# A change to a kernel

A Trainium2 kernel in raw Bass. Each change is traced through the code before it is run; then its result is given, and at the end why.

## The inputs

From the reference program:

~~~python
D_MODEL = 1024
BATCH = 1
SEQ = 1024
DEPTH = 1
DEC_BATCH = 8
DEC_SEQ = 8
PAST_LEN = 8192
PAGE_SIZE = 128
D_MIX = D_MODEL
POOL_WIDTH = D_MIX // 2
POOL_WINDOWS = (2, 4, 8, 16)
N_POOL_GROUPS = len(POOL_WINDOWS)
POOL_GROUP = POOL_WIDTH // N_POOL_GROUPS
POOL_BUF = max(POOL_WINDOWS) - 1
GLA_WIDTH = D_MIX - POOL_WIDTH
GLA_HEADS = 4
GLA_HEAD_V = GLA_WIDTH // GLA_HEADS
GLA_HEAD_K = GLA_HEAD_V // 2
GLA_KEY = GLA_HEADS * GLA_HEAD_K
GLA_GATE_RANK = 16
GLA_GATE_NORM = 16.0
GLA_CHUNK = 64
IN_SIZES = (POOL_WIDTH, GLA_KEY, GLA_KEY, GLA_WIDTH, GLA_GATE_RANK, GLA_WIDTH)
D_IN = sum(IN_SIZES)
D_FF = 2816
N_ADA = 9
EPS = 1e-6
kernel_name = "hymba_pool_gla_macaron_adaln_step"
_drawn_inputs = setup_inputs
def setup_inputs(seed: int = 0) -> dict:
    key = jax.random.key(seed)
    ks = jax.random.split(key, 24)
    def nrm(k, shape, scale=1.0):
        return jax.random.normal(k, shape, jnp.float32) * scale
    return {
        "x_prompt": nrm(ks[0], (BATCH, SEQ, D_MODEL)),
        "x_sample": nrm(ks[1], (DEC_BATCH, DEC_SEQ, D_MODEL)),
        "state_pool": nrm(ks[2], (DEPTH, DEC_BATCH, POOL_BUF, POOL_WIDTH)),
        "state_gla": nrm(ks[3], (DEPTH, DEC_BATCH, GLA_HEADS, GLA_HEAD_K, GLA_HEAD_V), 0.5),
        "c_prompt": nrm(ks[4], (BATCH, D_MODEL)),
        "c_sample": nrm(ks[5], (DEC_BATCH, D_MODEL)),
        "ln_ffn1": 1.0 + nrm(ks[6], (DEPTH, D_MODEL), 0.05),
        "ln_mix": 1.0 + nrm(ks[7], (DEPTH, D_MODEL), 0.05),
        "ln_ffn2": 1.0 + nrm(ks[8], (DEPTH, D_MODEL), 0.05),
        "w_ada": nrm(ks[9], (DEPTH, D_MODEL, N_ADA * D_MODEL), 0.5 * D_MODEL ** -0.5),
        "b_ada": nrm(ks[10], (DEPTH, N_ADA * D_MODEL), 0.01),
        "w_ffn1_up": nrm(ks[11], (DEPTH, D_MODEL, 2 * D_FF), D_MODEL ** -0.5),
        "w_ffn1_down": nrm(ks[12], (DEPTH, D_FF, D_MODEL), D_FF ** -0.5),
        "w_in": nrm(ks[13], (DEPTH, D_MODEL, D_IN), D_MODEL ** -0.5),
        "w_gk2": nrm(ks[14], (DEPTH, GLA_GATE_RANK, GLA_KEY), GLA_GATE_RANK ** -0.5),
        "b_gk2": nrm(ks[15], (DEPTH, GLA_KEY), 0.1),
        "w_pool": nrm(ks[16], (DEPTH, N_POOL_GROUPS, POOL_GROUP, POOL_GROUP), POOL_GROUP ** -0.5),
        "pool_scale": 1.0 + nrm(ks[17], (DEPTH, POOL_WIDTH), 0.1),
        "gla_norm": 1.0 + nrm(ks[18], (DEPTH, GLA_HEAD_V), 0.05),
        "w_out": nrm(ks[19], (DEPTH, D_MIX, D_MODEL), D_MIX ** -0.5),
        "w_ffn2_up": nrm(ks[20], (DEPTH, D_MODEL, 2 * D_FF), D_MODEL ** -0.5),
        "w_ffn2_down": nrm(ks[21], (DEPTH, D_FF, D_MODEL), D_FF ** -0.5),
        "ln_final": 1.0 + nrm(ks[22], (D_MODEL,), 0.05),
    }
def setup_inputs(seed=0):
    import zlib
    import numpy as np
    out = dict(_drawn_inputs(seed))
    spreads = {}
    factors = {'ln_ffn1': 5.772, 'ln_ffn2': 8.0, 'pool_scale': 9.245, 'gla_norm': 25.813}
    for name, (base, spread) in spreads.items():
        noise = np.random.default_rng([zlib.crc32(name.encode()), seed]).standard_normal(out[name].shape)
        drawn = base * np.exp(spread * noise) if base else spread * noise
        out[name] = __import__('jax').numpy.asarray(drawn.astype(out[name].dtype))
    for name, factor in factors.items():
        out[name] = (out[name] * factor).astype(out[name].dtype)
    return out
~~~

## The kernel

This version passes the check below. Parts that the changes do not touch are left out, as marked.

~~~python
from contextlib import ExitStack
import numpy as np
import concourse.bass as bass
from concourse import mybir
F32 = mybir.dt.float32
F32R = mybir.dt.float32r
U32 = mybir.dt.uint32
ALU = mybir.AluOpType
ACT = mybir.ActivationFunctionType
P = 128
D = 1024
KT = D // P
SEQ = 1024
NSEQ, TSEQ = 8, 8
NS = NSEQ * TSEQ
TOK = SEQ + NS
F = 2816
NF = F // P
FB = 2
NB = NF // FB
CH0 = (0, 384, 768)
CHN = (384, 384, 320)
NC = 3
CMAX = 384
LASTP = CHN[2] - NS
HEADS, DK, DV = 4, 64, 128
GC = 64
PW = (2, 4, 8, 16)
HALO = 15
EW = HALO + LASTP + NSEQ * (HALO + TSEQ)
SB = HALO + LASTP
SW = HALO + TSEQ
EPS = 1e-6
NADA = 9
AU = 512
NAU = NADA * D // AU
AU_FIRST = NAU - NB
V_U, V_Q, V_K, V_V, V_GLR, V_OG = 0, 512, 768, 1024, 1536, 1552
PROJ = ([("glr", 0, V_GLR)] + [("k", j, V_K + P * j) for j in range(2)] + [("q", j, V_Q + P * j) for j in range(2)]
        + [("v", j, V_V + P * j) for j in range(4)] + [("og", j, V_OG + P * j) for j in range(4)]
        + [("u", j, V_U + P * j) for j in range(4)])
NPROJ = len(PROJ)
WSTART = 5
UNITS = []
# ... lines 45 to 49 left out
NU = len(UNITS)
_w = [[("p", _c, 3), ("p", _c, 4)] + [("w", _c - 1, _k) for _k in range(7)] for _c in range(NC)]
_p = [("p", 0, _u) for _u in range(9)]
NORMS = {4: (1, _p[:4], _p[4], _p[5:]), 5: (2, _w[1][:4], _w[1][4], _w[1][5:]), 6: (0, _w[2][:4], _w[2][4], _w[2][5:]),
         7: (1, [("p", 2, 5), ("p", 2, 6)], ("p", 2, 7), [("p", 2, _u) for _u in range(8, 12)])}
LAST_NORM = (4, 5, 7)
CORE = {10: "K0", 11: "U0", 12: "O0 K1", 13: "U1 Q0", 14: "O1 K2", 15: "U2 Q1", 16: "O2"}
IDX = {(kind, j): i for i, (kind, j, _) in enumerate(PROJ)}
RING = 3
W_F1, W_MIX, W_F2 = 0, NB * 6, NB * 6 + NU
NWS = 3
NX = 9
LATE = (0, 3, 6, KT)
PAIRS = (3, 3, 2)
R_BADA, R_LN1, R_LNM, R_LN2, R_BGK, R_PS, R_GN, R_END = 0, 72, 80, 88, 96, 98, 102, 103
C_ID, C_RM, C_RATIO, C_CM, C_SM, C_SEQ, C_SEL, C_END = 0, 128, 576, 636, 700, 764, 772, 782
def constants():
    c = np.zeros((P, C_END), np.float32)
    c[:, C_ID:C_ID + P] = np.eye(P)
    c[:, C_RM:C_RM + CMAX] = (np.arange(CMAX) % GC != 0)
    c[:, C_RM + CMAX:C_RM + CMAX + NS] = (np.arange(NS) % TSEQ != 0)
# ... lines 71 to 79 left out
    def __init__(self, eng, sem):
        self.eng, self.sem, self.n, self.base, self.start = eng, sem, 0, None, 0
    def loop(self, i, per):
        self.base, self.start, self.per = i * per, self.n, per
    def end_loop(self, trips):
        assert self.n - self.start == self.per, (self.n - self.start, self.per)
        self.n = self.start + self.per * trips
        self.base = None
    def __call__(self, ins):
        self.n += 1
        ins.then_inc(self.sem, 1)
        self.eng.wait_ge(self.sem, self.n if self.base is None else self.base + self.n)
def program(nc, i, o):
    es = ExitStack()
    def sem(name):
        return es.enter_context(nc.semaphore(name))
    def sb(name, shape, dt=F32, ctx=es):
        return ctx.enter_context(nc.sbuf_tensor(name, shape, dt))
    with es:
        xT = sb("xT", [P, KT, TOK])
# ... lines 100 to 104 left out
        tmp = sb("tmp", [P, 8 * CMAX])
# ... lines 106 to 109 left out
        coef = sb("coef", [P, 3, KT, 9])
        def tb(k):
            return tmp[:, k * CMAX:(k + 1) * CMAX]
        with ExitStack() as ffn:
            wh = sb("wh", [P, 6, 1024], F32R, ffn)
            wl = sb("wl", [P, 6, 1024], F32R, ffn)
# ... lines 116 to 121 left out
            with ExitStack() as last:
                lnf = sb("lnf", [P, D], F32, last)
                rsf = sb("rsf", [P, 9, 8], F32, last)
        with ExitStack() as start:
            xin = sb("xin", [P, NX // 3, D], F32, start)
            vin = sb("vin", [R_END, P], F32, start)
            cin = sb("cin", [9, D], F32, start)
            ai2 = sb("ai2", [P, AU_FIRST - 4, KT, AU], F32, start)
        with ExitStack() as end:
            yst = sb("yst", [P, 2, D], F32, end)
        with ExitStack() as mix:
            qs = sb("qs", [P, 2, CMAX], F32, mix)
            ks = sb("ks", [P, 2, CMAX], F32, mix)
            bs = sb("bs", [P, 2, CMAX], F32, mix)
            t1 = sb("t1", [P, 2, CMAX], F32, mix)
            vs = sb("vs", [P, 3, 512], F32, mix)
            og = sb("og", [P, 4, CMAX], F32, mix)
            E = sb("E", [P, 4, EW], F32, mix)
            attS = sb("attS", [P, 4, P], F32, mix)
            S = sb("S", [P, 3, 2, DV], F32, mix)
# ... lines 142 to 146 left out
            TA = sb("TA", [P, EW], F32, mix)
            TB = sb("TB", [P, EW], F32, mix)
# ... lines 149 to 156 left out
        ps = [es.enter_context(nc.psum_tensor(f"bank{b}", [P, 512], F32)) for b in range(8)]
# ... lines 158 to 169 left out
        s_xacc = [sem("residual1"), sem("residual2")]
# ... lines 171 to 178 left out
        m_win = sem("window_sum"); m_p = sem("pooled"); m_z = sem("z_product"); m_zh = sem("z_high"); m_zs = sem("z_split")
        m_ut = sem("u_turned"); m_uc = sem("u_rows_copied"); m_ust = sem("u_rows_stored")
        m_init = sem("mix_zeroed")
        g_kd = sem("keys_copied"); g_at = sem("keys_turned_and_scores"); g_am = sem("scores_masked")
        g_u = sem("state_update"); g_s = sem("state_ready"); g_o = sem("gla_out"); g_sq = sem("gla_square")
        g_ss = sem("gla_sum"); g_y = sem("gla_rsqrt"); g_w = sem("gla_scaled"); g_f = sem("gla_gated"); g_hi = sem("gla_high"); g_lo = sem("gla_split")
        g_kx = sem("masked_keys"); g_su = sem("sample_update"); g_s0 = sem("sample_state")
        m_x = sem("mix_residual"); m_st = sem("states_stored")
        s_ft = sem("final_turned"); s_fsq = sem("final_squares"); s_fl = sem("final_mean"); s_fy = sem("final_rsqrt"); s_fo = sem("final_scaled")
        s_out = [sem("y_stored0"), sem("y_stored1")]; s_lnf = sem("ln_final_loaded"); s_cp = sem("pool_rows_passed")
        block = es.enter_context(nc.Block())
        ident = cst[:, C_ID:C_ID + P]
        def sample_rows(g):
            return E[:, g, SB:SB + NSEQ * SW].rearrange("p (s w) -> p s w", w=SW)
        def sample_u(g):
            return sample_rows(g)[:, :, HALO:SW]
        def seqs(ap):
            return ap.rearrange("p (s t) -> p s t", t=TSEQ)
        def norm_bank(q):
            return ps[7] if q >= 3 else ps[4 + q]
        def x_rows(t):
            if t < 3:
                return xin[:, t, :]
            return ws[:, t - 3, :] if t < 6 else tmp[:, D * (t - 6):D * (t - 5)]
        def square(q, k):
            return tb((6 if q < 3 else 0) + k % 2)
        def cols(w, c0):
            return w[:, c0:c0 + P].rearrange("(k p) n -> p k n", p=P)
        def unit_of(u, first):
            return (u % FB, u // FB) if first else divmod(u, NC)
        def ada_unit(u):
            return i["w_ada"][:, AU * u:AU * (u + 1)].rearrange("(k p) n -> p k n", p=P)
        @block.sync
        def _(sp):
            sp.dma_start(cst[:, :], i["const"]).then_inc(s_cst, 16)
# ... lines 214 to 218 left out
            def load_w(n, slot, src):
                if not isinstance(n, int) or n >= NWS:
                    sp.wait_ge(s_wsp, n - NWS + 1)
                sp.dma_start(ws[:, slot, :].rearrange("p (k n) -> p k n", n=P) if len(src.shape) == 3 else ws[:, slot, :],
                             src).then_inc(s_ws[slot], 16)
            def load_ada(n, slot, src):
                if not isinstance(n, int) or n >= 2:
                    sp.wait_ge(s_apc, n - 1)
                sp.dma_start(aws[:, slot, :], src).then_inc(s_aw[slot], 16)
            def ffn_tiles(up, down, base, b, adas=None):
# ... lines 229 to 235 left out
                for t, src in enumerate(srcs):
                    load_w(b * 6 + (base + t), (base + t) % NWS, src)
                    if adas == "start" and t == NWS - 1:
                        for u in range(4, AU_FIRST):
                            sp.dma_start(ai2[:, u - 4, :, :], ada_unit(u)).then_inc(s_ai[u], 16)
                        sp.dma_start(o["pool_s"][0, :, 0:HALO - TSEQ, :], i["state_pool"][0, :, TSEQ:HALO, :]).then_inc(s_cp, 16)
                if adas is not None:
                    for k in range(KT):
# ... lines 244 to 249 left out
            for g, (kind, c, u) in enumerate(UNITS):
# ... lines 251 to 260 left out
                if g == 0:
                    sp.wait_ge(s_down[0], 24 * NB)
                    sp.wait_ge(s_act[0], 6 * NB)
                    sp.dma_start(wg[:, :], i["w_gk2"]).then_inc(m_ld, 16)
                    sp.dma_start(wp[:, :, :], i["w_pool"].rearrange("g p n -> p g n")).then_inc(m_ld, 16)
                    sp.dma_start(rows[0:NSEQ * HALO, :], i["state_pool"].rearrange("a b r d -> (a b r) d")).then_inc(m_ld, 16)
                    for j in range(2):
                        sp.dma_start(S0[:, j, :, :], i["state_gla"][0, :, 2 * j:2 * j + 2, :, :]
                                     .rearrange("s h d e -> (h d) s e")).then_inc(m_ld, 16)
            sp.wait_ge(g_s0, NSEQ)
            for j in range(2):
                sp.dma_start(o["gla_s"][0, :, 2 * j:2 * j + 2, :, :].rearrange("s h d e -> (h d) s e"),
                             S0[:, j, :, :]).then_inc(m_st, 16)
            sp.wait_ge(s_down[0], 24 * NB)
            ffn_tiles(i["w_ffn2_up"], i["w_ffn2_down"], W_F2, 0)
            with sp.Fori(1, NB) as b:
                ffn_tiles(i["w_ffn2_up"], i["w_ffn2_down"], W_F2, b)
            sp.dma_start(lnf[:, :], i["ln_final"].rearrange("(a d) -> a d", a=1).broadcast_to([P, D])).then_inc(s_lnf, 16)
            yp = o["y_p"][0].rearrange("(t p) d -> t p d", p=P)
            for t in range(9):
                sp.wait_ge(s_fo, t + 1)
                if t < 8:
                    sp.dma_start(yp[t], yst[:, t % 2, :]).then_inc(s_out[t % 2], 16)
                else:
                    sp.dma_start(o["y_s"].rearrange("b t d -> (b t) d"), yst[0:NS, t % 2, :]).then_inc(s_out[t % 2], 16)
            sp.wait_ge(s_out[0], 16 * 5)
            sp.wait_ge(s_out[1], 16 * 4)
            sp.wait_ge(m_ust, 32)
            sp.wait_ge(m_st, 64)
            sp.wait_ge(s_cp, 16)
        @block.tensor
        def _(pe):
            def split_product(out, w_hi, w_lo, x_hi, x_lo, depth):
                for k in range(depth):
                    for a, (l, r) in enumerate(((w_hi, x_hi), (w_hi, x_lo), (w_lo, x_hi))):
                        mm = pe.matmul(out, l(k), r(k), start=(k == 0 and a == 0), stop=(k == depth - 1 and a == 2))
                return mm
            def ada_rows(bank, k, w):
                q = k % 4
                return pe.matmul(bank[32 * q:32 * q + 32, :], csT[:, k, :], w, start=(k < 4), stop=(k >= 4))
            def ada_piece(n, k, slot):
                pe.wait_ge(s_aw[slot], n * 64 + 16 * (k // 2 + 1))
                ada_rows(ps[7], k, aws[:, slot, :]).then_inc(s_apc, 1)
            def ada_select(bank):
                for a in range(4):
                    mm = pe.matmul(bank[:, 10 * a:10 * a + 10], aev[:, P * a:P * (a + 1)], cst[:, C_SEL:C_SEL + 10],
                                   start=True, stop=True)
                mm.then_inc(s_asel, 1)
            def ones_sum(q, n):
                pe.wait_ge(n_add, KT * (q + 1))
                if q >= 4:
                    pe.wait_ge(n_v, q)
                pe.matmul(norm_bank(q)[:, 0:n], ones[:, :], tb(2)[:, 0:n], start=True, stop=True).then_inc(n_ss, 1)
            def ffn(which, base, b, q0, adas, first, last):
                whi = lambda s: (lambda k: wh[:, s, P * k:P * (k + 1)])
                wlo = lambda s: (lambda k: wl[:, s, P * k:P * (k + 1)])
                for u in range(3 * FB):
                    f, c = unit_of(u, first)
                    sl = slice(CH0[c], CH0[c] + CHN[c])
                    if first and f == 0:
                        pe.wait_ge(n_lo, KT * (q0 + c + 1))
                    if c == 0:
                        pe.wait_ge(s_wsp, b * 6 + (base + 2 * f + 2))
                    if not (first and u < 2):
                        pe.wait_ge(s_a[which], b * 6 + (u - 1))
                    for half in range(2):
                        bank = ps[2 * (u % 2) + half][:, 0:CHN[c]]
                        s = 2 * f + half
                        mm = split_product(bank, whi(s), wlo(s), lambda k: hh[:, k, sl], lambda k: hl[:, k, sl], KT)
                    mm.then_inc(s_up[which], 1)
                    if first and which == 1 and u == 0:
                        ones_sum(q0 + 2, CHN[2])
                    if adas:
                        if u < 4:
                            if u == 0:
                                pe.wait_ge(s_ada, b + AU_FIRST)
                            ada_piece(b, 2 * u, 0)
                            ada_piece(b, 2 * u + 1, 1)
                pe.wait_ge(s_wsp, b * 6 + (base + 6))
                for c in range(NC):
                    sl = slice(CH0[c], CH0[c] + CHN[c])
                    pe.wait_ge(s_act[which], b * 6 + (4 + c))
                    for m in range(KT):
                        n = KT * c + m
                        if not (first and n < 3):
                            pe.wait_ge(s_xacc[which], b * 24 + (n - 2))
                        split_product(ps[4 + n % 3][:, 0:CHN[c]], lambda k: wh[:, 4 + k, P * m:P * (m + 1)],
                                      lambda k: wl[:, 4 + k, P * m:P * (m + 1)], lambda k: ah[:, k, sl],
                                      lambda k: al[:, k, sl], FB).then_inc(s_down[which], 1)
                        if which == 1 and last and n == 20:
                            final_turn(2)
                    if adas and c == 0:
                        pe.wait_ge(s_aevc, b + (AU_FIRST + 1))
                        ada_select(ps[7])
                    if which == 0 and last and c == 1:
                        pe.wait_ge(s_ada, NAU)
                        ones_sum(3, CHN[0])
                    if which == 1 and last and c == 1:
                        final_turn(0)
                        final_turn(1)
            def final_turn(t):
                w = P if t < 8 else NS
                if t >= 2:
                    pe.wait_ge(s_fo, t - 1)
                else:
                    pe.wait_ge(s_a[1], 6 * NB)
                pe.wait_ge(s_xacc[1], 24 * (NB - 1) + KT * (t // 3 + 1))
                for k in range(KT):
                    mm = pe.transpose(ps[2 * (t % 2) + k // 4][0:w, P * (k % 4):P * (k % 4 + 1)], xT[:, k, P * t:P * t + w], ident)
                mm.then_inc(s_ft, 1)
            pe.wait_ge(s_cst, 16)
            for t in range(NX):
                pe.wait_ge(s_x[t], 16)
                n = P if t < 8 else NS
                for a in range(2):
                    bank = 2 + (2 * t + a) % 4
                    if 2 * t + a >= 4:
                        pe.wait_ge(s_trev, 2 * t + a - 3)
# ... lines 379 to 388 left out
            pe.wait_ge(s_ones, 1)
            pe.wait_ge(s_trev, 2 * NX)
            for u in range(AU_FIRST + 1):
                if u:
# ... lines 393 to 408 left out
            pe.wait_ge(s_ada, NAU)
            pe.wait_ge(s_xacc[0], 24 * NB)
            def unit(g):
                kind, c, u = UNITS[g]
                pe.wait_ge(s_wsp, W_MIX + g + 1)
                if g >= RING:
                    before, cb, ub = UNITS[g - RING]
                    if before == "p":
                        pe.wait_ge(m_ev, NPROJ * cb + ub + 1)
                    else:
                        pe.wait_ge(m_x, KT * cb + ub + 1)
                s, sl = g % 2, slice(CH0[c], CH0[c] + CHN[c])
                split_product(ps[g % RING][:, 0:CHN[c]], lambda k: mwh[:, s, P * k:P * (k + 1)], lambda k: mwl[:, s, P * k:P * (k + 1)],
                              lambda k: hh[:, k, sl], lambda k: hl[:, k, sl], KT).then_inc(m_unit, 1)
            def turn_v(c, h):
                pe.wait_ge(m_ev, NPROJ * c + IDX["v", h] + 1)
                v = 4 * c + h
                if v >= 2:
                    pe.wait_ge(m_vc, v - 1)
                if h < 2:
                    pe.wait_ge(m_gkr, 2 * (c + 1))
                for t in range(PAIRS[c] + (c == 2)):
                    w = NS if c == 2 and t == 2 else P
                    mm = pe.transpose(ps[5 + h % 2][0:w, P * t:P * (t + 1)], vtmp[:, P * t:P * t + w], ident)
                mm.then_inc(m_vt, 1)
# ... lines 434 to 450 left out
            def update(c, p):
                t = 3 * c + p
                pe.wait_ge(g_am, t + 1)
                pe.wait_ge(m_vc, 4 * (c + 1))
                for a in range(2):
                    for h in range(HEADS):
                        mm = pe.matmul(ps[3 + a][DK * (h % 2):DK * (h % 2) + DK, P * (1 + h // 2):P * (2 + h // 2)],
                                       kdT[GC * a:GC * (a + 1), DK * h:DK * (h + 1)],
                                       vs[GC * a:GC * (a + 1), p, DV * h:DV * (h + 1)], start=True, stop=True)
                    mm.then_inc(g_u, 1)
# ... lines 461 to 485 left out
            def square_sum(c, p):
                t = 3 * c + p
                w = NS if t == 8 else P
                pe.wait_ge(g_sq, t + 1)
                pe.wait_ge(n_v, LAST_NORM[c] + 1)
                if t:
                    pe.wait_ge(g_f, t)
                if c == 2:
                    pe.wait_ge(m_bufc, 1)
                pe.matmul(ps[7][:, 0:4 * w], ones[:, :], tmp[:, 0:4 * w], start=True, stop=True).then_inc(g_ss, 1)
# ... lines 496 to 521 left out
            def sample_update(s):
                pe.wait_ge(g_kx, s + 1)
                if s >= 2:
                    pe.wait_ge(g_s0, s - 1)
                else:
                    pe.wait_ge(m_zs, 12)
                for h in range(HEADS):
                    mm = pe.matmul(ps[3 + s % 2][DK * (h % 2):DK * (h % 2) + DK, P * (h // 2):P * (h // 2 + 1)],
                                   kx[:, 256 * (s % 2) + DK * h:256 * (s % 2) + DK * (h + 1)],
                                   vs[0:NS, 2, DV * h:DV * (h + 1)], start=True, stop=True)
                mm.then_inc(g_su, 1)
# ... lines 533 to 573 left out
                    p = int(stage[1])
                    if stage[0] == "K":
                        keys_scores(c, p)
                    elif stage[0] == "O":
                        output(c, p)
                    elif stage[0] == "Q":
                        square_sum(c, p)
                    elif 3 * c + p < 8:
                        update(c, p)
            pe.wait_ge(m_x, KT * NC)
            pe.wait_ge(g_s0, NSEQ)
            ffn(1, W_F2, 0, 6, False, True, False)
            with pe.Fori(1, NB - 1) as b:
                ffn(1, W_F2, b, 6, False, False, False)
            ffn(1, W_F2, NB - 1, 6, False, False, True)
            for t in range(3, 9):
                final_turn(t)
        @block.scalar
        def _(act):
            step = Steps(act, s_acts)
            def split_hi(n, slot, dst):
                if isinstance(n, int):
                    act.wait_ge(s_ws[slot], 16 * (n // NWS + 1))
                else:
                    act.wait_ge(s_ws[slot], n[0] * 32 + 16 * (n[1] // NWS + 1))
                act.activation(dst, ws[:, slot, :], ACT.Copy).then_inc(s_whi, 1)
            def norm_squares(q, c, k_from=0, k_to=KT):
                n = CHN[c]
                for k in range(k_from, k_to):
                    if k >= 2 or 0 < q < 3:
                        act.wait_ge(n_add, KT * q + k - 1)
                    elif q:
                        act.wait_ge(n_lo, KT * q)
                    act.activation(square(q, k)[:, 0:n], xT[:, k, CH0[c]:CH0[c] + n], ACT.Square).then_inc(n_sq, 1)
            def norm_rsqrt(q, c):
                n = CHN[c]
                act.wait_ge(n_ss, q + 1)
                if 0 < q < 3:
                    act.wait_ge(n_v, q)
                act.activation(tb(0)[:, 0:n], norm_bank(q)[:, 0:n], ACT.Ln, scale=1.0 / D, bias=EPS).then_inc(n_ln, 1)
                act.wait_ge(n_ln, q + 1)
                act.activation(tb(1)[:, 0:n], tb(0)[:, 0:n], ACT.Exp, scale=-0.5).then_inc(n_y, 1)
            def norm_high(q, c, k_from, k_to):
                n = CHN[c]
                sh = ada[:, (0, 3 * KT, 6 * KT)[q // 3]:(KT, 4 * KT, 7 * KT)[q // 3], :]
                m = n if c < 2 else LASTP
                for k in range(k_from, k_to):
                    act.wait_ge(n_yk, KT * q + k + 1)
                    ins = act.activation(hh[:, k, CH0[c]:CH0[c] + m], tb(3 + k % 2)[:, 0:m], ACT.Identity, bias=sh[:, k, 0:1])
                    if c == 2:
                        ins = act.activation(hh[:, k, SEQ:TOK], tb(3 + k % 2)[:, m:n], ACT.Copy)
                    ins.then_inc(n_hi, 1)
            def norm(q, c):
                norm_squares(q, c)
                norm_rsqrt(q, c)
                norm_high(q, c, 0, KT)
            def ffn(which, base, b, first, last):
                for u in range(3 * FB):
                    f, c = unit_of(u, first)
                    n = CHN[c]
                    act.wait_ge(s_up[which], b * 6 + (u + 1))
                    if not (first and u == 0):
                        act.wait_ge(s_a[which], b * 6 + u)
                    act.activation(tb(6)[:, 0:n], ps[2 * (u % 2)][:, 0:n], ACT.Silu).then_inc(s_silu[which], 1)
                    act.wait_ge(s_a[which], b * 6 + (u + 1))
                    act.activation(ah[:, f, CH0[c]:CH0[c] + n], tb(7)[:, 0:n], ACT.Copy).then_inc(s_ahi[which], 1)
                    if u == 0:
                        if not first:
                            act.wait_ge(s_down[which], b * 24)
                        for t in (4, 5):
                            split_hi((b, base + t) if not isinstance(b, int) else b * 6 + base + t, t % 3, wh[:, t, :])
                    if first and u == 0:
                        norm_rsqrt(6 * which + 2, 2)
                    if first and u < 3:
                        norm_high(6 * which + 2, 2, LATE[u], LATE[u + 1])
                    if u == (4 if first else 3) and not last:
                        for t in (0, 1):
                            split_hi((b, base + 6 + t) if not isinstance(b, int) else b * 6 + base + 6 + t, t % 3, wh[:, t, :])
                if not last:
                    for t in (2, 3):
                        split_hi((b, base + 6 + t) if not isinstance(b, int) else b * 6 + base + 6 + t, t % 3, wh[:, t, :])
# ... lines 655 to 685 left out
            def core_squares(c, p):
                t = 3 * c + p
                w = NS if t == 8 else P
                act.wait_ge(g_o, t + 1)
                if p == 0:
                    act.wait_ge(n_lo, KT * (LAST_NORM[c] + 1))
                else:
                    act.wait_ge(g_ss, t)
                for a in range(2):
                    ins = act.activation(tmp[:, 2 * w * a:2 * w * (a + 1)].rearrange("p (j n) -> p j n", j=2),
                                         ps[5 + a][:, 0:2 * P].rearrange("p (j n) -> p j n", j=2)[:, :, 0:w], ACT.Square)
                ins.then_inc(g_sq, 1)
            def core_rsqrt(c, p):
                t = 3 * c + p
                w = NS if t == 8 else P
                act.wait_ge(g_ss, t + 1)
                if t:
                    act.wait_ge(g_y, t)
                    act.wait_ge(g_f, t)
                act.activation(tmp[:, 512:512 + 4 * w], ps[7][:, 0:4 * w], ACT.Ln, scale=1.0 / DV, bias=EPS).then_inc(g_ln, 1)
                act.wait_ge(g_ln, t + 1)
                act.activation(tmp[:, 1024:1024 + 4 * w], tmp[:, 512:512 + 4 * w], ACT.Exp, scale=-0.5).then_inc(g_y, 1)
            def after(c, g):
                sl = slice(CH0[c], CH0[c] + CHN[c])
                act.wait_ge(m_z, 4 * c + g + 1)
                act.activation(hh[:, g, sl], ps[3 + g % 2][:, 0:CHN[c]], ACT.Copy, scale=vec[:, R_PS + g:R_PS + g + 1]).then_inc(m_zh, 1)
                if g == 0:
                    core_rsqrt(c, 2)
                if g == 2:
                    act.wait_ge(g_f, 3 * c + 3)
                    act.activation(hh[:, 4:8, sl], og[:, :, 0:CHN[c]], ACT.Copy).then_inc(g_hi, 1)
            for g, (kind, c, u) in enumerate(UNITS):
# ... lines 718 to 761 left out
                for q, (nc_, s_sq, s_sum, s_hi) in NORMS.items():
                    if (kind, c, u) in s_sq:
                        k, per = s_sq.index((kind, c, u)), KT // len(s_sq)
                        if k == 0:
                            if q < 6:
                                act.wait_ge(s_xacc[0], 24 * (NB - 1) + KT * (nc_ + 1))
                            else:
                                act.wait_ge(m_x, KT * (nc_ + 1))
                            if q in (5, 6):
                                act.wait_ge(g_f, 3 * (q - 4))
# ... lines 772 to 800 left out
                if u in (13, 15):
                    core_rsqrt(c, (u - 13) // 2)
            act.wait_ge(m_x, KT * NC)
            norm_squares(8, 2)
            ffn(1, W_F2, 0, True, False)
            with act.Fori(1, NB - 1) as b:
                ffn(1, W_F2, b, False, False)
            ffn(1, W_F2, NB - 1, False, True)
            for t in range(9):
                w = P if t < 8 else NS
                act.wait_ge(s_ft, t + 1)
                for a in range(2):
                    step(act.activation(tmp[0:w, 0:512], ps[2 * (t % 2) + a][0:w, :], ACT.Square, accum_out=rsf[0:w, t, a:a + 1]))
                step(act.activation(rsf[0:w, t, 2:3], rsf[0:w, t, 0:1], ACT.Identity, bias=rsf[0:w, t, 1:2]))
                act.activation(rsf[0:w, t, 3:4], rsf[0:w, t, 2:3], ACT.Sqrt, scale=1.0 / D, bias=EPS).then_inc(s_fy, 1)
        @block.gpsimd
        def _(gp):
            gp.memset(csT[:, :, :], 0.0).then_inc(s_cs, 1)
            gp.memset(ones[:, :], 1.0).then_inc(s_ones, 1)
            def norm(q, c):
                n = CHN[c]
                if q:
                    gp.wait_ge(n_ss, q)
                for k in range(KT):
                    gp.wait_ge(n_sq, KT * q + k + 1)
                    if k == 0:
                        gp.tensor_copy(tb(2)[:, 0:n], square(q, 0)[:, 0:n]).then_inc(n_add, 1)
                    else:
                        gp.wait_ge(n_add, KT * q + k)
                        gp.tensor_tensor(tb(2)[:, 0:n], tb(2)[:, 0:n], square(q, k)[:, 0:n], ALU.add).then_inc(n_add, 1)
            for q in range(4):
                norm(q, q % 3)
            gp.wait_ge(s_down[0], 24 * NB)
            gp.wait_ge(s_act[0], 6 * NB)
            gp.wait_ge(m_unit, 1)
            gp.memset(attS[:, :, :], 0.0).then_inc(m_init, 1)
# ... lines 837 to 839 left out
            for c in range(NC):
# ... lines 841 to 843 left out
                W = HALO + m if c < 2 else EW
# ... lines 845 to 866 left out
        def _(dve):
            step = Steps(dve, s_dve)
            def norm_coef(q, scale_vec, row):
                step(dve.scalar_tensor_tensor(out=coef[:, q, :, :], in0=ada[:, scale_vec * KT:(scale_vec + 1) * KT, :], scalar=1.0,
                                              in1=vec[:, row:row + KT].unsqueeze(2).broadcast_to([P, KT, 9]), op0=ALU.add, op1=ALU.mult))
            def half_gain(v):
                a = ada[:, v * KT:(v + 1) * KT, :]
                step(dve.tensor_scalar(a, a, 0.5, None, ALU.mult))
            def split_lo(n, slot, dst, high):
                dve.wait_ge(s_whi, n + 1)
                dve.tensor_tensor(dst, ws[:, slot, :], high.bitcast(F32), ALU.subtract).then_inc(s_wsp, 1)
            def norm(q, c, part):
                n = CHN[c]
                m = n if c < 2 else LASTP
                k0 = (0, 3 * KT, 6 * KT)[q // 3]
                sh, co = ada[:, k0:k0 + KT, :], coef[:, q // 3, :, :]
                v, t3, R = tb(3)[:, 0:n], tb(4)[:, 0:n], tb(5)[:, 0:n]
                if part == 0:
                    norm_factor(q, n, v, t3, R)
                    return
                def scaled(k):
                    yb = tb(3 + k % 2)
                    ins = dve.scalar_tensor_tensor(out=yb[:, 0:m], in0=xT[:, k, CH0[c]:CH0[c] + m], scalar=co[:, k, 0:1],
                                                   in1=R[:, 0:m], op0=ALU.mult, op1=ALU.mult)
                    if c == 2:
                        step(dve.tensor_tensor(yb[:, m:n], xT[:, k, SEQ:TOK], R[:, m:n], ALU.mult))
                        step(dve.tensor_tensor(seqs(yb[:, m:n]), seqs(yb[:, m:n]),
                                               co[:, k, 1:9].unsqueeze(2).broadcast_to([P, NSEQ, TSEQ]), ALU.mult))
                        ins = dve.tensor_tensor(seqs(yb[:, m:n]), seqs(yb[:, m:n]),
                                                sh[:, k, 1:9].unsqueeze(2).broadcast_to([P, NSEQ, TSEQ]), ALU.add)
                    ins.then_inc(n_yk, 1)
                if part == 1:
                    scaled(0)
                    return
                k = part - 2
                if k + 1 < KT:
                    if k:
                        dve.wait_ge(n_lo, KT * q + k)
                    scaled(k + 1)
                yb = tb(3 + k % 2)
                dve.wait_ge(n_hi, KT * q + k + 1)
                ins = dve.scalar_tensor_tensor(out=hl[:, k, CH0[c]:CH0[c] + m], in0=yb[:, 0:m], scalar=sh[:, k, 0:1],
                                               in1=hh[:, k, CH0[c]:CH0[c] + m].bitcast(F32), op0=ALU.add, op1=ALU.subtract)
                if c == 2:
                    ins = dve.tensor_tensor(hl[:, k, SEQ:TOK], yb[:, m:n], hh[:, k, SEQ:TOK].bitcast(F32), ALU.subtract)
                ins.then_inc(n_lo, 1)
            def norm_all(q, c):
                for part in range(10):
                    norm(q, c, part)
            def norm_factor(q, n, v, t3, R):
                dve.wait_ge(n_ln, q + 1)
                if q:
                    dve.wait_ge(n_lo, KT * q)
                y = tb(1)[:, 0:n]
                dve.tensor_scalar(v, norm_bank(q)[:, 0:n], 1.0 / D, EPS, ALU.mult, ALU.add)
                dve.wait_ge(n_y, q + 1)
                step(dve.tensor_tensor(t3, y, y, ALU.mult))
                step(dve.scalar_tensor_tensor(out=t3, in0=t3, scalar=-0.5, in1=v, op0=ALU.mult, op1=ALU.mult))
                dve.scalar_tensor_tensor(out=R, in0=t3, scalar=1.5, in1=y, op0=ALU.add, op1=ALU.mult).then_inc(n_v, 1)
                dve.wait_ge(n_v, q + 1)
            def add_residual(bank, k, c, gain, done):
                m = CHN[c] if c < 2 else LASTP
                xs = xT[:, k, CH0[c]:CH0[c] + m]
                ins = dve.scalar_tensor_tensor(out=xs, in0=bank[:, 0:m], scalar=ada[:, gain + k, 0:1], in1=xs, op0=ALU.mult, op1=ALU.add)
                if c == 2:
                    t = tb(7)[:, NS * (k % 2):NS * (k % 2 + 1)]
                    step(dve.tensor_tensor(seqs(t), seqs(bank[:, m:m + NS]),
                                           ada[:, gain + k, 1:9].unsqueeze(2).broadcast_to([P, NSEQ, TSEQ]), ALU.mult))
                    ins = dve.tensor_tensor(xT[:, k, SEQ:TOK], xT[:, k, SEQ:TOK], t, ALU.add)
                ins.then_inc(done, 1)
            def ada_sums(bank):
                dve.tensor_copy(aev[:, :], bank[:, :]).then_inc(s_aevc, 1)
            def ada_store(n, bank):
                dve.wait_ge(s_asel, n + 1)
                dve.tensor_tensor(ada[:, bass.ds(n * 4, 4), :], bank[:, 0:40].rearrange("p (a s) -> p a s", s=10)[:, :, 0:9],
                                  vec[:, bass.ds(n * 4, 4)].unsqueeze(2).broadcast_to([P, 4, 9]), ALU.add).then_inc(s_ada, 1)
            def ffn(which, base, b, gain, first, last, adas):
                if not first:
                    dve.wait_ge(s_xacc[which], b * 24)
                for u in range(3 * FB):
                    f, c = unit_of(u, first)
                    n = CHN[c]
                    dve.wait_ge(s_silu[which], b * 6 + (u + 1))
                    if not (first and u == 0):
                        dve.wait_ge(s_act[which], b * 6 + u)
                    dve.tensor_tensor(tb(7)[:, 0:n], tb(6)[:, 0:n], ps[2 * (u % 2) + 1][:, 0:n], ALU.mult).then_inc(s_a[which], 1)
                    dve.wait_ge(s_ahi[which], b * 6 + (u + 1))
                    dve.tensor_tensor(al[:, f, CH0[c]:CH0[c] + n], tb(7)[:, 0:n], ah[:, f, CH0[c]:CH0[c] + n].bitcast(F32),
                                      ALU.subtract).then_inc(s_act[which], 1)
                    if u == 0:
                        for t in (4, 5):
                            split_lo(b * 6 + (base + t), t % 3, wl[:, t, :], wh[:, t, :])
                    if first and u < 3:
                        for part in range(LATE[u] + 2 * (u > 0), LATE[u + 1] + 2):
                            norm(6 * which + 2, 2, part)
                    if u == (4 if first else 3) and not last:
                        for t in (0, 1):
                            split_lo(b * 6 + (base + 6 + t), t % 3, wl[:, t, :], wh[:, t, :])
                    if u == 4 and adas:
                        dve.wait_ge(s_apc, b * KT + KT)
                        ada_sums(ps[7])
                for c in range(NC):
                    for k in range(KT):
                        n = KT * c + k
                        dve.wait_ge(s_down[which], b * 24 + (n + 1))
                        add_residual(ps[4 + n % 3], k, c, gain, s_xacc[which])
                        if not last and n in (3, 6):
                            t = n // 3 + 1
                            split_lo(b * 6 + (base + 6 + t), t % 3, wl[:, t, :], wh[:, t, :])
                        if last and which == 0 and n >= 14:
                            if n == 14:
                                dve.wait_ge(s_xacc[0], 24 * (NB - 1) + KT)
                            norm(3, 0, n - 14)
                        if last and which == 1 and n in (17, 20, 23):
                            final((n - 17) // 3)
                    if adas and c == 0:
                        ada_store(b + AU_FIRST, ps[7])
                        if last:
                            dve.wait_ge(s_ada, NAU)
                            norm_coef(1, 4, R_LNM)
                            norm_coef(2, 7, R_LN2)
                            half_gain(8)
            def final(t):
                if t == 0:
                    dve.wait_ge(s_lnf, 16)
                w = P if t < 8 else NS
                r = rsf[0:w, t, :]
                dve.wait_ge(s_fy, t + 1)
                step(dve.reciprocal(r[:, 4:5], r[:, 3:4]))
                step(dve.tensor_scalar(r[:, 5:6], r[:, 2:3], 1.0 / D, EPS, ALU.mult, ALU.add))
                step(dve.tensor_tensor(r[:, 6:7], r[:, 4:5], r[:, 4:5], ALU.mult))
                step(dve.scalar_tensor_tensor(out=r[:, 6:7], in0=r[:, 6:7], scalar=-0.5, in1=r[:, 5:6], op0=ALU.mult, op1=ALU.mult))
                step(dve.scalar_tensor_tensor(out=r[:, 7:8], in0=r[:, 6:7], scalar=1.5, in1=r[:, 4:5], op0=ALU.add, op1=ALU.mult))
                if t >= 2:
                    dve.wait_ge(s_out[t % 2], 16 * (t // 2))
                for a in range(2):
                    ins = dve.scalar_tensor_tensor(out=yst[0:w, t % 2, 512 * a:512 * (a + 1)], in0=ps[2 * (t % 2) + a][0:w, :],
                                                   scalar=r[:, 7:8], in1=lnf[0:w, 512 * a:512 * (a + 1)], op0=ALU.mult, op1=ALU.mult)
                ins.then_inc(s_fo, 1)
            def ffn_all(which, base, gain, adas):
                ffn(which, base, 0, gain, True, False, adas)
                for_samples = (NB - 2)
                with dve.Fori(1, NB - 1) as b:
                    step.loop(b - 1, KT)
                    ffn(which, base, b, gain, False, False, adas)
                step.end_loop(for_samples)
                ffn(which, base, NB - 1, gain, False, True, adas)
# ... lines 1014 to 1047 left out
            def gated(c, p):
                t = 3 * c + p
                w = NS if t == 8 else P
                dve.wait_ge(g_sq, t + 1)
                dve.wait_ge(m_ev, NPROJ * c + IDX["og", 3] + 1)
                for h2 in range(2):
                    gate = og[:, h2:4:2, P * p:P * p + w]
                    ins = dve.scalar_tensor_tensor(out=gate, in0=ps[5 + h2][:, 0:2 * P].rearrange("p (j n) -> p j n", j=2)[:, :, 0:w],
                                                   scalar=vec[:, R_GN:R_GN + 1], in1=gate, op0=ALU.mult, op1=ALU.mult)
                ins.then_inc(g_w, 1)
# ... lines 1058 to 1077 left out
            def pooled(c, g):
                m = CHN[c] if c < 2 else LASTP
                dve.wait_ge(m_win, 4 * c + g + 1)
                W = HALO + m if c < 2 else EW
                T = (TA, TB)[g % 2]
                dve.scalar_tensor_tensor(out=E[:, g, HALO:W], in0=T[:, HALO:W], scalar=1.0 / PW[g], in1=E[:, g, HALO:W],
                                         op0=ALU.mult, op1=ALU.subtract).then_inc(m_p, 1)
# ... lines 1085 to 1103 left out
            def sample_keys(s):
                if s >= 2:
                    dve.wait_ge(g_su, s - 1)
                dve.tensor_scalar(kx[:, 256 * (s % 2):256 * (s % 2 + 1)], kdT[0:NS, :],
                                  cst[0:NS, C_SEQ + s:C_SEQ + s + 1], None, ALU.mult).then_inc(g_kx, 1)
            def sample_state(s):
                dve.wait_ge(g_su, s + 1)
                for j in range(2):
                    ins = dve.scalar_tensor_tensor(out=S0[:, j, s, :], in0=S0[:, j, s, :], scalar=dec[:, j, 4 + s:5 + s],
                                                   in1=ps[3 + s % 2][:, P * j:P * (j + 1)], op0=ALU.mult, op1=ALU.add)
                ins.then_inc(g_s0, 1)
            for t in range(NX):
                n = P if t < 8 else NS
                for a in range(2):
                    dve.wait_ge(s_tr, 1 + 2 * t + a)
                    dve.tensor_copy(xT[:, 4 * a:4 * a + 4, P * t:P * t + n],
                                    ps[2 + (2 * t + a) % 4][:, 0:4 * n].rearrange("p (k n) -> p k n", k=4)).then_inc(s_trev, 1)
            dve.wait_ge(s_tr, 2 * NX + 1)
            step(dve.tensor_copy(vec[:, 0:R_END], ps[0][:, 0:R_END]))
            for u in range(AU_FIRST):
# ... lines 1124 to 1142 left out
            for g in range(2):
                split_lo(W_MIX + g, g % NWS, mwl[:, g, :], mwh[:, g, :])
            dve.wait_ge(s_xacc[0], 24 * NB)
            for g, (kind, c, u) in enumerate(UNITS):
                if (kind, c, u) == ("w", 2, 0):
                    for k in range(4):
                        after(2, k)
                dve.wait_ge(m_unit, g + 1)
                if g + 2 < NU:
                    split_lo(W_MIX + g + 2, (W_MIX + g + 2) % NWS, mwl[:, g % 2, :], mwh[:, g % 2, :])
                elif g + 2 == NU:
                    for t in range(4):
                        split_lo(W_F2 + t, (W_F2 + t) % NWS, wl[:, t, :], wh[:, t, :])
                if kind == "w":
                    add_residual(ps[g % RING], u, c, 5 * KT, m_x)
                    if c == 2 and u < NSEQ // 2:
                        for s in (2 * u, 2 * u + 1):
                            sample_state(s)
                            if s + 2 < NSEQ:
                                sample_keys(s + 2)
                for q, (nq, _, s_sum, s_hi) in NORMS.items():
                    if (kind, c, u) == s_sum:
                        norm(q, nq, 0)
                    if (kind, c, u) in s_hi:
                        k = s_hi.index((kind, c, u))
                        for part in range(2 * k + 2 - (k == 0), 2 * k + 4):
                            norm(q, nq, part)
                if kind == "p":
                    if c and u < 4:
                        after(c - 1, u)
# ... lines 1173 to 1175 left out
                    def chunks(tensor, a):
                        if a == 0:
                            return tensor[:, :, 0:m].rearrange("p j (c t) -> p j c t", t=GC)
                        return tensor[:, :, m:n].rearrange("p j (c t) -> p j c t", t=TSEQ)
# ... lines 1180 to 1247 left out
_INS = ("x_prompt", "x_sample", "state_pool", "state_gla", "c_prompt", "c_sample", "ln_ffn1", "ln_mix", "ln_ffn2", "w_ada", "b_ada",
        "w_ffn1_up", "w_ffn1_down", "w_in", "w_gk2", "b_gk2", "w_pool", "pool_scale", "gla_norm", "w_out", "w_ffn2_up",
        "w_ffn2_down", "ln_final")
_LAYER = ("w_ada", "w_ffn1_up", "w_ffn1_down", "w_in", "w_gk2", "w_pool", "w_out", "w_ffn2_up", "w_ffn2_down")
_OUTS = (("y_p", (1, SEQ, D)), ("y_s", (NSEQ, TSEQ, D)), ("pool_p", (1, 1, HALO, 512)), ("gla_p", (1, 1, HEADS, DK, DV)),
         ("pool_s", (1, NSEQ, HALO, 512)), ("gla_s", (1, NSEQ, HEADS, DK, DV)))
def kernel(**inputs):
# ... lines 1255 to 1258 left out
    for name in _INS + ("const",):
# ... lines 1260 to 1263 left out
        i[name] = nc.dram_tensor(f"in_{name}", a.shape, F32, kind="ExternalInput").ap()
    for name, shape in _OUTS:
        o[name] = nc.dram_tensor(f"out_{name}", shape, F32, kind="ExternalOutput").ap()
# ... lines 1267 to 1270 left out
~~~

## The check

Each version is built for the chip and then run in the instruction-level simulator with its race detector on. The run must end, and the outputs must be finite and agree with the reference within bounds. A version can fail by a data race, a semaphore race, a deadlock, NaN or inf, wrong values, a read of memory that it has not written, or a refusal by the build. The simulator fills memory that was never written with NaN and refuses most reads of bytes that still belong to an earlier tile.

## Change 1, to the kernel above

~~~diff
--- before.py
+++ after.py
@@ -58,6 +58,7 @@
 RING = 3
 W_F1, W_MIX, W_F2 = 0, NB * 6, NB * 6 + NU
 NWS = 3
+NYST = 4
 NX = 9
 LATE = (0, 3, 6, KT)
 PAIRS = (3, 3, 2)
@@ -128,7 +129,7 @@
             cin = sb("cin", [9, D], F32, start)
             ai2 = sb("ai2", [P, AU_FIRST - 4, KT, AU], F32, start)
         with ExitStack() as end:
-            yst = sb("yst", [P, 2, D], F32, end)
+            yst = sb("yst", [P, NYST, D], F32, end)
         with ExitStack() as mix:
             qs = sb("qs", [P, 2, CMAX], F32, mix)
             ks = sb("ks", [P, 2, CMAX], F32, mix)
@@ -185,7 +186,7 @@
         g_kx = sem("masked_keys"); g_su = sem("sample_update"); g_s0 = sem("sample_state")
         m_x = sem("mix_residual"); m_st = sem("states_stored")
         s_ft = sem("final_turned"); s_fsq = sem("final_squares"); s_fl = sem("final_mean"); s_fy = sem("final_rsqrt"); s_fo = sem("final_scaled")
-        s_out = [sem("y_stored0"), sem("y_stored1")]; s_lnf = sem("ln_final_loaded"); s_cp = sem("pool_rows_passed")
+        s_out = [sem(f"y_stored{k}") for k in range(NYST)]; s_lnf = sem("ln_final_loaded"); s_cp = sem("pool_rows_passed")
         block = es.enter_context(nc.Block())
         ident = cst[:, C_ID:C_ID + P]
         def sample_rows(g):
@@ -201,7 +202,9 @@
                 return xin[:, t, :]
             return ws[:, t - 3, :] if t < 6 else tmp[:, D * (t - 6):D * (t - 5)]
         def square(q, k):
-            return tb((6 if q < 3 else 0) + k % 2)
+            return tb(6 + k % 2) if q < 3 else tb((0, 1, 3, 4)[k % 4])
+        def turned(t, a):
+            return ps[2 * (t if t < 2 else (t - 2) % 4) + a]
         def cols(w, c0):
             return w[:, c0:c0 + P].rearrange("(k p) n -> p k n", p=P)
         def unit_of(u, first):
@@ -280,11 +283,11 @@
             for t in range(9):
                 sp.wait_ge(s_fo, t + 1)
                 if t < 8:
-                    sp.dma_start(yp[t], yst[:, t % 2, :]).then_inc(s_out[t % 2], 16)
+                    sp.dma_start(yp[t], yst[:, t % NYST, :]).then_inc(s_out[t % NYST], 16)
                 else:
-                    sp.dma_start(o["y_s"].rearrange("b t d -> (b t) d"), yst[0:NS, t % 2, :]).then_inc(s_out[t % 2], 16)
-            sp.wait_ge(s_out[0], 16 * 5)
-            sp.wait_ge(s_out[1], 16 * 4)
+                    sp.dma_start(o["y_s"].rearrange("b t d -> (b t) d"), yst[0:NS, t % NYST, :]).then_inc(s_out[t % NYST], 16)
+            for k in range(NYST):
+                sp.wait_ge(s_out[k], 16 * len(range(k, NX, NYST)))
             sp.wait_ge(m_ust, 32)
             sp.wait_ge(m_st, 64)
             sp.wait_ge(s_cp, 16)
@@ -321,6 +324,9 @@
                         pe.wait_ge(n_lo, KT * (q0 + c + 1))
                     if c == 0:
                         pe.wait_ge(s_wsp, b * 6 + (base + 2 * f + 2))
+                    if first and which == 1 and u == 1:
+                        pe.wait_ge(m_x, KT * NC)
+                        pe.wait_ge(g_s0, NSEQ)
                     if not (first and u < 2):
                         pe.wait_ge(s_a[which], b * 6 + (u - 1))
                     for half in range(2):
@@ -360,13 +366,17 @@
                         final_turn(1)
             def final_turn(t):
                 w = P if t < 8 else NS
-                if t >= 2:
+                if t < 2:
+                    pe.wait_ge(s_a[1], 6 * NB)
+                elif t < 4:
                     pe.wait_ge(s_fo, t - 1)
-                else:
-                    pe.wait_ge(s_a[1], 6 * NB)
+                elif t >= 6:
+                    pe.wait_ge(s_fo, t - 3)
+                if t >= 4:
+                    pe.wait_ge(s_xacc[1], 24 * NB)
                 pe.wait_ge(s_xacc[1], 24 * (NB - 1) + KT * (t // 3 + 1))
                 for k in range(KT):
-                    mm = pe.transpose(ps[2 * (t % 2) + k // 4][0:w, P * (k % 4):P * (k % 4 + 1)], xT[:, k, P * t:P * t + w], ident)
+                    mm = pe.transpose(turned(t, k // 4)[0:w, P * (k % 4):P * (k % 4 + 1)], xT[:, k, P * t:P * t + w], ident)
                 mm.then_inc(s_ft, 1)
             pe.wait_ge(s_cst, 16)
             for t in range(NX):
@@ -580,8 +590,7 @@
                         square_sum(c, p)
                     elif 3 * c + p < 8:
                         update(c, p)
-            pe.wait_ge(m_x, KT * NC)
-            pe.wait_ge(g_s0, NSEQ)
+            pe.wait_ge(m_x, KT * NC - 1)
             ffn(1, W_F2, 0, 6, False, True, False)
             with pe.Fori(1, NB - 1) as b:
                 ffn(1, W_F2, b, 6, False, False, False)
@@ -600,8 +609,9 @@
             def norm_squares(q, c, k_from=0, k_to=KT):
                 n = CHN[c]
                 for k in range(k_from, k_to):
-                    if k >= 2 or 0 < q < 3:
-                        act.wait_ge(n_add, KT * q + k - 1)
+                    depth = 2 if q < 3 else 4
+                    if k >= depth or 0 < q < 3:
+                        act.wait_ge(n_add, KT * q + k - depth + 1)
                     elif q:
                         act.wait_ge(n_lo, KT * q)
                     act.activation(square(q, k)[:, 0:n], xT[:, k, CH0[c]:CH0[c] + n], ACT.Square).then_inc(n_sq, 1)
@@ -810,7 +820,7 @@
                 w = P if t < 8 else NS
                 act.wait_ge(s_ft, t + 1)
                 for a in range(2):
-                    step(act.activation(tmp[0:w, 0:512], ps[2 * (t % 2) + a][0:w, :], ACT.Square, accum_out=rsf[0:w, t, a:a + 1]))
+                    step(act.activation(tmp[0:w, 0:512], turned(t, a)[0:w, :], ACT.Square, accum_out=rsf[0:w, t, a:a + 1]))
                 step(act.activation(rsf[0:w, t, 2:3], rsf[0:w, t, 0:1], ACT.Identity, bias=rsf[0:w, t, 1:2]))
                 act.activation(rsf[0:w, t, 3:4], rsf[0:w, t, 2:3], ACT.Sqrt, scale=1.0 / D, bias=EPS).then_inc(s_fy, 1)
         @block.gpsimd
@@ -997,10 +1007,10 @@
                 step(dve.tensor_tensor(r[:, 6:7], r[:, 4:5], r[:, 4:5], ALU.mult))
                 step(dve.scalar_tensor_tensor(out=r[:, 6:7], in0=r[:, 6:7], scalar=-0.5, in1=r[:, 5:6], op0=ALU.mult, op1=ALU.mult))
                 step(dve.scalar_tensor_tensor(out=r[:, 7:8], in0=r[:, 6:7], scalar=1.5, in1=r[:, 4:5], op0=ALU.add, op1=ALU.mult))
-                if t >= 2:
-                    dve.wait_ge(s_out[t % 2], 16 * (t // 2))
+                if t >= NYST:
+                    dve.wait_ge(s_out[t % NYST], 16 * (t // NYST))
                 for a in range(2):
-                    ins = dve.scalar_tensor_tensor(out=yst[0:w, t % 2, 512 * a:512 * (a + 1)], in0=ps[2 * (t % 2) + a][0:w, :],
+                    ins = dve.scalar_tensor_tensor(out=yst[0:w, t % NYST, 512 * a:512 * (a + 1)], in0=turned(t, a)[0:w, :],
                                                    scalar=r[:, 7:8], in1=lnf[0:w, 512 * a:512 * (a + 1)], op0=ALU.mult, op1=ALU.mult)
                 ins.then_inc(s_fo, 1)
             def ffn_all(which, base, gain, adas):
@@ -1150,9 +1160,6 @@
                 dve.wait_ge(m_unit, g + 1)
                 if g + 2 < NU:
                     split_lo(W_MIX + g + 2, (W_MIX + g + 2) % NWS, mwl[:, g % 2, :], mwh[:, g % 2, :])
-                elif g + 2 == NU:
-                    for t in range(4):
-                        split_lo(W_F2 + t, (W_F2 + t) % NWS, wl[:, t, :], wh[:, t, :])
                 if kind == "w":
                     add_residual(ps[g % RING], u, c, 5 * KT, m_x)
                     if c == 2 and u < NSEQ // 2:
@@ -1160,6 +1167,9 @@
                             sample_state(s)
                             if s + 2 < NSEQ:
                                 sample_keys(s + 2)
+                if g + 2 >= NU:
+                    for t in ((0, 1), (2, 3))[g + 2 - NU]:
+                        split_lo(W_F2 + t, (W_F2 + t) % NWS, wl[:, t, :], wh[:, t, :])
                 for q, (nq, _, s_sum, s_hi) in NORMS.items():
                     if (kind, c, u) == s_sum:
                         norm(q, nq, 0)
~~~

### Trace

1. Hunks in order.
 - `NYST = 4`; `yst` grows from two to four slots, and `s_out` to four semaphores.
 - `square` uses tb(0), tb(1), tb(3), tb(4) for q >= 3.
 - New `turned(t, a)` picks the PSUM banks of the final transposes.
 - SP stores and end waits go by `t % NYST`.
 - PE `ffn`: the waits `m_x` 24 and `g_s0` 8 move to u == 1 of the second FFN, with `m_x` 23 in front of it.
 - `final_turn`: new waits and banks. `norm_squares`: depth 4 for q >= 3.
 - ACT and DVE final code use `turned`, and DVE waits on `s_out` from t = 4.
 - DVE unit loop: the W_F2 `split_lo` calls are spread over the last two units, after the residual.

2. `yst` memory. The sibling stacks `ffn`, `start`, `end` and `mix` open one after another, so `yst` should start where `wh` starts. `wh` is [P, 6, 1024] of 4 bytes, 24 KiB per partition, in slots of 4 KiB. `yst` was 8 KiB (wh slots 0-1) and is now 16 KiB (slots 0-3). Does it reach slots 4-5, which the down matmuls still read while `final(0)` writes? 4 x 1024 floats ends exactly where slot 4 begins, so no. Slots 0-3 hold up weights. DVE's `final` waits `s_fy`, which follows `s_ft`, and `final_turn(0)` waits `s_a[1]` at 6*NB, so all up products have been consumed. With `last` set, no split refills slots 0-3. `lnf` and `rsf` come later in the `ffn` stack, beyond both `wh` and `wl`.

3. `yst` recycling. t = 0..3 write slots 0..3 unguarded for the first time; t = 4 waits `s_out[0]` >= 16, t = 5, 6, 7 wait 16 on semaphores 1, 2, 3, and t = 8 waits `s_out[0]` >= 32. Each store adds 16 to its own slot's semaphore, and one store per semaphore is in flight, since the next is issued only after `s_fo`, itself behind that wait. End waits: range(0, 9, 4) has three members, so 48; the others have two, so 32. The counts match the nine stores.

4. `turned` banks: t = 0 gives 0,1; 1 gives 2,3; 2 gives 0,1; 3 gives 2,3; 4 gives 4,5; 5 gives 6,7; 6 gives 0,1; 7 gives 2,3; 8 gives 4,5. The previous holder must have been read by ACT and DVE.
 - t = 2 waits `s_fo` 1 (t = 0) and t = 3 waits `s_fo` 2 (t = 1).
 - t = 6 waits 3 (t = 2), t = 7 waits 4 (t = 3), t = 8 waits 5 (t = 4).
 - t = 4, 5 have no `s_fo` wait. Banks 4-6 belong to the down products; `s_xacc[1]` >= 24*NB says every residual has read them. Bank 7's last use is `ones_sum(8)`, read by ACT's Ln and by DVE's `norm_factor` in the first block, many dependencies earlier.
 DVE reads tile t after `s_fy` t+1, which follows ACT's squares of that tile, so the two engines never share a bank at one time; PE runs ahead only in other banks. The Trainium skill warns that any two engines in one bank and quadrant collide, and these waits keep them apart.

5. Cycle check on the finals. `final_turn(2)` at n == 20 needs `s_fo` 1; DVE's `final(0)` comes at n == 17 and needs down products up to 18 and `final_turn(0)`, already issued after c == 1. t = 4 needs all 24 residuals, whose matmuls precede it on PE; DVE's `final(2)` after n == 23 needs `final_turn(2)`, also earlier. No cycle.

6. Early start of the second FFN. NU = 3 * (17 + 8) = 75, so the last units g = 72, 73, 74 are in banks 0, 1, 2. Does u = 0, writing banks 0 and 1, overwrite an unread unit? `m_x` >= 23 means the residual of g = 73 is complete, hence also g = 72. Bank 2 is still being read for g = 74, but u = 0 does not touch it. u = 1 writes banks 2 and 3 after `m_x` 24 and `g_s0` 8; bank 3 held sample update s = 6. Banks 4-6 are used later still; bank 7 is written by `ones_sum(8)` after u = 0, behind `n_add` 72.

7. Other things the removed wait ordered. ACT has its own `act.wait_ge(m_x, KT * NC)` before `norm_squares(8, 2)` and `ffn`. ACT writes wh slot 4 after `s_up[1]` 1, over what was `vs[:, 2]` (floats 4096-4608); its reader is PE's sample_update, earlier on PE, where the skill says matmuls complete in program order. DVE's wl slots 4-5 come after that high half.

8. Operands of u = 0 and 1. u = 0 is (f 0, c 0): `s_wsp` >= W_F2 + 2, slots 0-1. u = 1 is (f 1, c 0): W_F2 + 4, slots 2-3. DVE delivers 0, 1 at g = 73 and 2, 3 at g = 74, in the order of n, so `s_wsp` counts hold. Index `g + 2 - NU` is 0 then 1, in range. `wl` is written later than before, never earlier.

9. Could the delayed splits lock? At g = 73 DVE needs `m_unit` 74, the residual, then `s_whi` W_F2+1 and +2. The load of W_F2+3 needs `s_wsp` W_F2+1, given by split 0; it feeds the split at g = 74. PE units 73 and 74 need only `s_wsp` up to W_F2. `ones_sum(8)` after u = 0 waits `n_add` 72, fed by ACT after `m_x` 24, which DVE gives before its last splits. No loop shows; ACT's own W_F2 high halves sit in left-out lines, but their order relative to the DVE counts is unchanged.

10. Square buffers. k = 0..3 wait `n_lo` KT*q, so q-1's readers of tb(3) and tb(4) (`norm_high`, `hl`) are finished. k = 4 waits `n_add` KT*q + 1 (square 0 consumed), k = 7 waits KT*q + 4 (square 3). Pool uses the same `square`. `norm_rsqrt` writes tb(0) after `n_ss` q+1, and DVE writes tb(3) after `n_ln`, so all adds are done.

11. Do tb(3), tb(4) (floats 1152-1920) clash with the GLA core's `tmp[:, 1024:1536]`? q = 5 and 6 wait `g_f` 3 and 6; q = 4 precedes core 0; q = 7 falls after `g_f` 6 and before core 2, whose `core_squares` wait `n_lo` 64. q = 8 follows `m_x` 24, behind `g_f` 9 through `g_hi` and the w units. The body of `normed` is left out, as are some projection evacuations; a use of tb(3) there outside these intervals cannot be read, and nothing printed shows one.

12. Weighing. Every new slot, bank and count closes on a printed wait. The riskiest new access is u = 0 writing banks 0 and 1 while the residual of g = 74 is pending; `pe.wait_ge(m_x, KT * NC - 1)` closes it because that unit is in bank 2. Second is yst slots 2-3 over `wh`, closed by the `s_a[1]` wait. A pass is forecast, with doubt left for the hidden uses of `tmp`.

Verdict before the run: it passes the check (chance of passing: 85 in 100).

### Result

The version passed the check.

## Why change 1 passed

A near version deadlocked:

~~~text
DeadlockException: Deadlock detected!
simulate(): machine quiescent with 6 timeline(s) still parked — deadlock:
  The program has branches, so an instruction said to be still to come may never run.
  Core 0: PE is stuck at I-4613 (EventSemaphore, just before kernel.py:532): masked_keys (Sem195) is 2 and must be >= 3. Everything found on this core that adds to it has run; DVE I-9658 (TensorScalarPtr, kernel.py:1110) is the last in program order.
[cut]
~~~

From that version to this one (the hunks that bear on the fault; 8 others are left out):

~~~diff
--- before.py
+++ after.py
@@ -1156,7 +1163,4 @@
                 if kind == "w":
                     add_residual(ps[g % RING], u, c, 5 * KT, m_x)
-                if g + 2 >= NU:
-                    for t in ((0, 1), (2, 3))[g + 2 - NU]:
-                        split_lo(W_F2 + t, (W_F2 + t) % NWS, wl[:, t, :], wh[:, t, :])
                     if c == 2 and u < NSEQ // 2:
                         for s in (2 * u, 2 * u + 1):
@@ -1164,4 +1168,7 @@
                             if s + 2 < NSEQ:
                                 sample_keys(s + 2)
+                if g + 2 >= NU:
+                    for t in ((0, 1), (2, 3))[g + 2 - NU]:
+                        split_lo(W_F2 + t, (W_F2 + t) % NWS, wl[:, t, :], wh[:, t, :])
                 for q, (nq, _, s_sum, s_hi) in NORMS.items():
                     if (kind, c, u) == s_sum:
~~~

The easiest place to break was the DVE unit loop, where the W_F2 `split_lo` calls share a stretch with the sample work. In this version `if g + 2 >= NU:` stands after the block `if c == 2 and u < NSEQ // 2:`, so that block still belongs to `if kind == "w":` and runs `sample_state(s)` for u = 0 to 3 and, where `s + 2 < NSEQ`, `sample_keys(s + 2)` for u = 0 to 2.

In the near version the split block stood directly after `add_residual(...)`, and the sample block, at the same indentation as before, thereby became part of `if g + 2 >= NU:`. That holds only for the last two units. With the `w` units of chunk 2 last (the list is left out, and the message agrees), those have u = 6 and 7, so `u < NSEQ // 2` is false and the sample block never runs.

The message shows it: `masked_keys` (`g_kx`) is 2 and must be >= 3, and everything found that adds to it has run. Two increments came from elsewhere, likely `sample_keys(0)` and `sample_keys(1)` in left-out lines; `sample_update(2)` waits `pe.wait_ge(g_kx, s + 1)`, which is 3. The deciding rule comes from code and message: a wait needs an increment that is executed. The early start of `ffn(1, ...)` is kept sound by `m_x` >= 23 for banks 0 and 1.

On a chip. No chip run of this version is shown, and a pass in the simulator leaves that open.

The trace in hindsight. The forecast was right. Steps 3, 4 and 6 decided it; slots, banks and counts recount correctly.

Step 9 asks about a lock but checks only the split, load and PE waits; it never checks that `sample_keys` and `sample_state` keep their condition, which is where the near version broke.

Step 8, "`wl` is written later than before, never earlier", is false as an absolute: it fits slots 0-3. Slots 4-5 follow `s_up[1]` 1, whose product now starts at `m_x` 23, not 24, so they can be written earlier.

Steps 2 and 7 assumed the stack layout, step 6 inferred 75 units from a left-out list, and step 11 left open the hidden uses of `tmp`. The pass settles these doubts for the simulator.

To carry over. When a block is inserted inside a loop body between a statement and a following indented `if`, check which condition now owns the lines below, and count whether every semaphore increment there still runs as often as its waits require.
